# A change to a kernel

A Trainium2 kernel in raw Bass. Each change is traced through the code before it is run; then its result is given, and at the end why.

## The inputs

From the reference program:

~~~python
D_MODEL = 1024
BATCH = 1
SEQ = 512
DEPTH = 2
GRID_W = 64
CTX_LEN = 256
N_MIXERS = 3
RMS_EPS = 1e-6
CONV_WIDTH = 3
HGRN_HEADS = 8
HGRN_HEAD_DIM = D_MODEL // HGRN_HEADS
HGRN_CHUNK = 32
S5_GROUP = 16
S5_GROUPS = D_MODEL // S5_GROUP
S5_STATE = 64
S5_MIN_STEP = 1e-3
S5_MAX_STEP = 1e-1
S5_CLIP = 1e-4
PEER_HEADS = 8
PEER_NKEYS = 128
PEER_EXPERTS = PEER_NKEYS * PEER_NKEYS
PEER_QDIM = 256
PEER_HALF = PEER_QDIM // 2
PEER_TOPK = 16
PEER_BLOCK = 128
PEER_V_SCALE = 0.5
kernel_name = 'hybrid_conv_hgrn2_s5_peer_dit'
_drawn_inputs = setup_inputs
def setup_inputs(seed: int = 0) -> dict:
    key = jax.random.key(seed)
    ks = iter(jax.random.split(key, 40))
    nrm = lambda shape, scale: scale * jax.random.normal(next(ks), shape, jnp.float32)
    n_a, n_b, n_c = (_n_layers_of(kk) for kk in range(N_MIXERS))
    D = D_MODEL
    inv = D ** -0.5
    G, P, GC = S5_GROUPS, S5_STATE, S5_GROUP
    lam_im0 = math.pi * jnp.arange(P, dtype=jnp.float32)
    return {
        'x': nrm((BATCH, SEQ, D), 1.0),
        'c': nrm((BATCH, D), 1.0),
        'ctx': nrm((BATCH, CTX_LEN, D), 1.0),
        'c_ctx': nrm((D,), 1.0),
        'ada_w': nrm((DEPTH, D, 6 * D), 0.5 * inv),
        'ada_b': nrm((DEPTH, 6 * D), 0.02),
        'norm1_g': 1.0 + nrm((DEPTH, D), 0.02),
        'norm2_g': 1.0 + nrm((DEPTH, D), 0.02),
        'conv_w_in': nrm((n_a, D, 3 * D), inv),
        'conv_k': nrm((n_a, CONV_WIDTH, D), CONV_WIDTH ** -0.5),
        'conv_w_out': nrm((n_a, D, D), inv),
        'hgrn_w_in': nrm((n_b, D, 5 * D), inv),
        'hgrn_lb': nrm((DEPTH, 2, D), 0.1),
        'hgrn_norm_g': 1.0 + nrm((n_b, D), 0.02),
        'hgrn_w_out': nrm((n_b, D, D), inv),
        's5_lambda_re': -0.5 + nrm((n_c, 2, G, P), 0.01),
        's5_lambda_im': lam_im0 + nrm((n_c, 2, G, P), 0.01),
        's5_log_step': jax.random.uniform(next(ks), (n_c, 2, G), jnp.float32, math.log(S5_MIN_STEP), math.log(S5_MAX_STEP)),
        's5_b_re': nrm((n_c, G, P, GC), (2 * GC) ** -0.5),
        's5_b_im': nrm((n_c, G, P, GC), (2 * GC) ** -0.5),
        's5_c_re': nrm((n_c, 2, G, GC, P), (2 * P) ** -0.5),
        's5_c_im': nrm((n_c, 2, G, GC, P), (2 * P) ** -0.5),
        's5_d': nrm((n_c, D), 1.0),
        's5_w_glu': nrm((n_c, D, 2 * D), inv),
        'peer_w_q': nrm((DEPTH, D, PEER_HEADS * PEER_QDIM), inv),
        'peer_keys': nrm((DEPTH, PEER_HEADS, 2, PEER_NKEYS, PEER_HALF), PEER_HALF ** -0.5),
        'peer_u': nrm((DEPTH, PEER_EXPERTS, D), inv),
        'peer_v': nrm((DEPTH, PEER_EXPERTS, D), PEER_V_SCALE),
        'final_g': 1.0 + nrm((D,), 0.02),
    }
def setup_inputs(seed=0):
    import zlib
    import numpy as np
    out = dict(_drawn_inputs(seed))
    spreads = {}
    factors = {'ctx': 8.0,
     'c_ctx': 8.0,
     'norm1_g': 2.881,
     'norm2_g': 26.456,
     'hgrn_lb': 8.0,
     'hgrn_norm_g': 42.514,
     'final_g': 2.717}
    for name, (base, spread) in spreads.items():
        noise = np.random.default_rng([zlib.crc32(name.encode()), seed]).standard_normal(out[name].shape)
        drawn = base * np.exp(spread * noise) if base else spread * noise
        out[name] = __import__('jax').numpy.asarray(drawn.astype(out[name].dtype))
    for name, factor in factors.items():
        out[name] = (out[name] * factor).astype(out[name].dtype)
    return out
~~~

## The kernel

This version passes the check below. Parts that the changes do not touch are left out, as marked.

~~~python
from contextlib import ExitStack
import concourse.bass as bass
from concourse import mybir
from concourse.alu_op_type import AluOpType as ALU
ACT = mybir.ActivationFunctionType
# ... lines 6 to 11 stand in the diff
KC = D // P
SEQ, CTX = 512, 256
TOK = SEQ + CTX
GRID_W = 64
HEADS = 8
TOPK = 16
NKEYS = 128
LISTS = 2 * HEADS
CHUNK = 32
XCH = SEQ // CHUNK
CCH = CTX // CHUNK
NCH = XCH + CCH
EPS = 1e-6
LOWEST = -3.0e38
RAW = 4
SPLIT = 2
STAGE_T = 32
# ... lines 29 to 38 stand in the diff
class Trunk:
    def __init__(self, nc, ctx, a):
        self.nc, self.a = nc, a
        def sb(name, shape, dt=F32):
            return ctx.enter_context(nc.sbuf_tensor(name, shape, dt))
        def sem(name):
            return ctx.enter_context(nc.semaphore(name))
        self.own = []
# ... lines 47 to 51 left out
        self.raw = sb("w_raw", [P, RAW, D])
        self.w_hi = sb("w_hi", [P, SPLIT, D], F32R)
        self.w_lo = sb("w_lo", [P, SPLIT, D], F32R)
        self.ident = sb("ident", [P, P])
        self.ones = sb("ones", [P, P])
        self.iota = sb("iota", [P, P])
# ... lines 58 to 62 left out
        self.psum = ctx.enter_context(nc.psum_tensor("psum", [P, 8, 512], F32))
        self.raw_in = [sem(f"raw_in{i}") for i in range(RAW)]
        self.raw_at = [0] * RAW
        self.rows_in = [sem(f"rows_in{i}") for i in range(max(UBUF, *VBUF))]
        self.rows_at = [0] * len(self.rows_in)
        self.hi_done = sem("w_hi_done")
        self.lo_done = sem("w_lo_done")
        self.tile_done = sem("tile_product_done")
# ... lines 71 to 76 stand in the diff
    def retire(self):
        with self.nc.Block() as block:
            @block.gpsimd
            def _(pool):
                for s in self.own:
                    pool.sem_clear(s)
        self.own = []
        self.own_ctx.close()
    def settle(self, eng):
        eng.sem_inc(self.settled, 1)
    def load(self, sp, src, i, slot, n_raw, turn):
        sp.wait_ge(self.lo_done, i + (self.tiles + RAW - n_raw + 1))
        sp.dma_start(self.raw[:, slot, :], src).then_inc(self.raw_in[slot], 16)
    def hi(self, act, i, slot, s, turn):
        act.wait_ge(self.raw_in[slot], turn * 16 + (self.raw_at[slot] + 16))
        act.wait_ge(self.tile_done, i + (self.tiles + 1))
        act.activation(self.w_hi[:, s, :], self.raw[:, slot, :], ACT.Copy).then_inc(self.hi_done, 1)
    def lo(self, pool, i, slot, s):
        pool.wait_ge(self.hi_done, i + (self.tiles + 1))
        pool.tensor_tensor(self.w_lo[:, s, :], self.raw[:, slot, :], self.w_hi[:, s, :].bitcast(F32),
                           ALU.subtract).then_inc(self.lo_done, 1)
    def context_h(self, scope, tag):
        self.hc_hi = scope.enter_context(self.nc.sbuf_tensor("hc_hi" + tag, [P, KC, CTX], F32R))
        self.hc_lo = scope.enter_context(self.nc.sbuf_tensor("hc_lo" + tag, [P, KC, CTX], F32R))
    def moving(self, tokens):
        x = [(self.h_hi[:, :, 0:min(tokens, SEQ)], self.h_lo[:, :, 0:min(tokens, SEQ)])]
        return x + ([(self.hc_hi[:], self.hc_lo[:])] if tokens == TOK else [])
    def product(self, pe, i, s, moving, ks=range(KC)):
        if ks[0] == 0:
            pe.wait_ge(self.lo_done, i + (self.tiles + RAW + 1))
            pe.wait_ge(self.acc_free[s], i // 2 + (self.tiles // 2 + 1))
        for k in ks:
# ... lines 109 to 115 stand in the diff
        if ks[-1] == KC - 1:
            last.then_inc(self.tile_done, 1)
# ... lines 118 to 124 stand in the diff
    def end_stage(self, n, n_raw):
        self.tiles += n
        for s in range(n_raw):
            self.raw_at[s] += 16 * n // n_raw
def norm_scales(t, dve, layer, done):
    for n in range(2):
        at = 24 * n + KC
        dve.scalar_tensor_tensor(out=t.gs[:, layer, n], in0=t.mod[:, layer, :, at:at + KC], scalar=1.0,
                                 in1=t.gains[:, 2 * n + layer].unsqueeze(1).to_broadcast([P, 2, KC]),
                                 op0=ALU.add, op1=ALU.mult).then_inc(done, 1)
def stage_setup(t):
    nc, a = t.nc, t.a
    with ExitStack() as ctx:
        sb = lambda n, s, d=F32: ctx.enter_context(nc.sbuf_tensor(n, s, d))
# ... lines 139 to 145 left out
        row = sb("mod_row", [2, 6 * D])
        aw = sb("ada_w", [P, 3, KC, 512])
        small_in, x_in = t.sem("small_in"), t.sem("x_in")
        aw_in = [t.sem(f"ada_in{i}") for i in range(3)]
        const_done, id_zero = t.sem("const_done"), t.sem("id_zero")
        silu_done, row_mm, row_out = t.sem("silu_done"), t.sem("row_mm"), t.sem("row_out")
        flipped, mod_done, lb_step, lb_exp = t.sem("flipped"), t.sem("mod_done"), t.sem("lb_step"), t.sem("lb_exp")
        N = 6 * D // 512
        with nc.Block() as block:
            @block.sync
            def _(sp):
# ... lines 157 to 160 left out
                with sp.Fori(0, N // 3) as q:
                    for s in range(3):
                        sp.wait_ge(row_mm, q * 3 + (s + 1))
                        sp.dma_start(aw[:, s], a["ada_w"][bass.ds(q * 3 + s, 1)].rearrange(
# ... lines 165 to 169 left out
            def _(pool):
                pool.memset(t.ident[:], 0.0).then_inc(id_zero, 1)
# ... lines 172 to 180 left out
            def _(act):
# ... lines 182 to 185 left out
                with act.Fori(0, N // 2) as q:
                    for s in range(2):
                        act.wait_ge(row_mm, q * 2 + (3 + s + 1))
                        act.activation(row[:, bass.ds(q * 1024 + s * 512, 512)], t.psum[0:2, s, :],
                                       ACT.Copy).then_inc(row_out, 1)
            @block.tensor
            def _(pe):
                pe.sem_inc(row_mm, 3)
                pe.sem_inc(row_out, 2)
                pe.sem_inc(t.lo_done, RAW)
                pe.sem_inc(t.tile_done, SPLIT)
                for x in range(2):
                    pe.sem_inc(t.acc_free[x], 1)
# ... lines 199 to 213 left out
            def _(dve):
# ... lines 215 to 217 left out
                dve.tensor_tensor(lbr[:], lbr[:], lbm[:].unsqueeze(1).to_broadcast([P, 2, 2, KC]),
                                  ALU.subtract).then_inc(lb_step, 1)
# ... lines 220 to 239 left out
def stage_norm(t, layer, n, tokens):
# ... lines 241 to 245 left out
    with ExitStack() as ctx:
        sb = lambda nm, s, d=F32: ctx.enter_context(nc.sbuf_tensor(nm + tag, s, d))
# ... lines 248 to 254 left out
        xn_done, hi_done, lo_done = (t.sem(s + tag) for s in ("xn_", "hi_", "lo_"))
        stored = t.sem("stored" + tag) if final else None
        h_hi, h_lo = (t.h_hi, t.hc_hi), (t.h_lo, t.hc_lo)
        shift = lambda k, c: t.mod[:, layer, c, 24 * n + k:24 * n + k + 1]
        with nc.Block() as block:
            @block.scalar
            def _(act):
# ... lines 262 to 266 left out
                act.activation(rs[:], t.acc(0, tokens), ACT.Sqrt, bias=t.eps[:],
                               scale=1.0 / D).then_inc(root, 1)
# ... lines 269 to 326 left out
def stage_conv(t, y_hi, y_lo):
    nc = t.nc
    T = TOK
    n = 3 * KC
    BODY = 12
    ADA_SLOTS = 6
    ADA = 48 * BODY // n
    with ExitStack() as ctx:
        sb = lambda nm, s, d=F32: ctx.enter_context(nc.sbuf_tensor(nm, s, d))
# ... lines 336 to 342 left out
        product = sb("ada_product", [P, D])
        dots = sb("ada_dots", [P, 2, ADA])
# ... lines 345 to 351 left out
        with nc.Block() as block:
# ... lines 353 to 399 left out
            def _(dve):
# ... lines 401 to 405 left out
                def ada(q, j):
# ... lines 407 to 409 left out
                    row = aw[:, j % ADA_SLOTS]
# ... lines 411 to 505 left out
def stage_rank(t, layer, tokens, top, top_i, h_tok):
    nc = t.nc
    blocks = tokens // P
    n, BODY = LISTS, 4
    tag = f"r{layer}"
    with ExitStack() as ctx:
        sb = lambda nm, s, d=F32: ctx.enter_context(nc.sbuf_tensor(nm + tag, s, d))
# ... lines 513 to 519 left out
        S = SPARSE[layer]
# ... lines 521 to 524 left out
        with nc.Block() as block:
# ... lines 526 to 538 left out
            def _(pe):
                pe.wait_ge(k_in, 16)
                def turn_h(pe):
# ... lines 542 to 568 left out
            def _(act):
                act.sem_inc(s_done, 1)
                act.sem_inc(taken, 2)
                def query(c, i):
                    t.wait_product(act, c)
                    act.wait_ge(s_mm, c + 1)
                    act.activation(qT[:, i % 2], t.acc(i % SPLIT, tokens),
                                   ACT.Copy).then_inc(q_done, 1)
                    act.wait_ge(q_done, c + 1)
                    act.sem_inc(t.acc_free[i % SPLIT], 1)
                def score(c, i):
# ... lines 580 to 586 left out
                    act.wait_ge(s_cp, (c + 1) * ((blocks + 3) // 4))
                    act.sem_inc(s_done, 1)
                act.sem_inc(s_mm, 2)
                for i in range(SPLIT):
                    t.hi(act, i, i % RAW, i % SPLIT, 0)
                for s in range(S):
                    act.wait_ge(h_turned, s + 1)
                    act.activation(h_tok[:, s], t.psum[:, 6:8, :].rearrange("p b n -> p (b n)"),
                                   ACT.Copy).then_inc(h_tok_done, 1)
# ... lines 596 to 607 left out
            def _(dve):
                for s in range(S):
                    t0 = tokens - (S - s) * P
                    hi, lo = (t.hc_hi, t.hc_lo) if t0 >= SEQ else (t.h_hi, t.h_lo)
                    at = slice(t0 % SEQ, t0 % SEQ + P)
                    dve.tensor_tensor(h_sum[:, s], hi[:, :, at].bitcast(F32), lo[:, :, at].bitcast(F32),
                                      ALU.add).then_inc(h_sum_done, 1)
                with dve.Fori(0, n // BODY) as q:
                    for i in range(BODY):
# ... lines 617 to 620 left out
                        for b in range(blocks):
                            dve.max(t8[:, s, b, 0], sc[:, s, b]).then_inc(rank, 1)
                        dve.wait_ge(rank, c * (5 * blocks) + blocks)
                        t.settle(dve)
                        for b in range(blocks):
                            dve.max_index(i8[:, s, b, 0], t8[:, s, b, 0], sc[:, s, b]).then_inc(rank, 1)
                        dve.wait_ge(rank, c * (5 * blocks) + 2 * blocks)
                        t.settle(dve)
                        for b in range(blocks):
                            dve.match_replace(sc[:, s, b], t8[:, s, b, 0], sc[:, s, b], LOWEST).then_inc(rank, 1)
                        dve.wait_ge(rank, c * (5 * blocks) + 3 * blocks)
                        t.settle(dve)
                        for b in range(blocks):
                            dve.max(t8[:, s, b, 1], sc[:, s, b]).then_inc(rank, 1)
                        dve.wait_ge(rank, c * (5 * blocks) + 4 * blocks)
                        t.settle(dve)
                        for b in range(blocks):
                            dve.max_index(i8[:, s, b, 1], t8[:, s, b, 1], sc[:, s, b]).then_inc(rank, 1)
                        dve.wait_ge(rank, c * (5 * blocks) + 5 * blocks)
                        dst = lambda x: x[:, :, bass.ds(c, 1), :].rearrange("p b a k -> p b (a k)")
                        dve.tensor_copy(dst(top), t8[:, s].rearrange("p b a k -> p b (a k)")).then_inc(taken_v, 1)
                        dve.tensor_copy(dst(top_i), i8[:, s].rearrange("p b a k -> p b (a k)")).then_inc(taken_v, 1)
                        dve.wait_ge(taken_v, c * 2 + 2)
                        dve.sem_inc(taken, 1)
        t.end_stage(n, RAW)
def stage_gates(t, layer, tokens, top, top_i, h_tok, idx, weight, g_dram, act_dram):
    nc = t.nc
    S = SPARSE[layer]
# ... lines 649 to 726 stand in the diff
                    between()
                    flat = lambda h: cand[:, h].rearrange("p a b -> p (a b)")
                    for part in range(2):
                        o = 8 * part
                        t.settle(dve)
                        for h in range(HEADS):
                            last = dve.max(best[:, h, o:o + 8], flat(h))
                        step(last)
                        between()
                        t.settle(dve)
                        for h in range(HEADS):
                            last = dve.max_index(pos[:, h, o:o + 8], best[:, h, o:o + 8], flat(h))
                        step(last)
                        between()
                        if part == 0:
                            t.settle(dve)
                            for h in range(HEADS):
                                last = dve.match_replace(flat(h), best[:, h, 0:8], flat(h), LOWEST)
                            step(last)
                            between()
                    pf = pos[:].rearrange("p h k -> p (h k)")
                    dve.tensor_single_scalar(half_u[:, 0], pf, 4, ALU.logical_shift_right)
                    step(dve.tensor_single_scalar(half_u[:, 1], pf, 15, ALU.bitwise_and))
                    dve.tensor_copy(topf[:], top_i[:, b])
                    step(dve.tensor_copy(half[:], half_u[:]))
# ... lines 752 to 757 stand in the diff
                            bc(t.iota[:, 0:K].unsqueeze(1).unsqueeze(1), [P, HEADS, K, K]), ALU.is_equal))
                        between()
                        step(dve.tensor_tensor(pick[:], pick[:], bc(tf[:, :, c, :].unsqueeze(2), [P, HEADS, K, K]),
                                               ALU.mult))
# ... lines 762 to 854 stand in the diff
                    act.sem_inc(stored[x], 16)
                    act.sem_inc(spilled[x], 16)
                def ahead(c):
                    t.wait_product(act, c)
                    if c + SPLIT < NKEYS:
                        t.hi(act, c + SPLIT, (c + SPLIT) % RAW, c % SPLIT, (c + SPLIT) // RAW)
                    act.wait_ge(spilled[c % 2], 16 * (c // 2 + 1))
# ... lines 862 to 867 stand in the diff
                        act.wait_ge(stored[s % 2], 16 * (s // 2 + 1))
                    act.wait_ge(g_mm, g + 1)
                    act.activation(stage[:, s % 2, :, 4 * x:4 * x + 4],
                                   t.psum[:, 4 + g % 2, :].rearrange("p (t j) -> p j t", j=NKEYS),
                                   ACT.Copy).then_inc(g_cp, 1)
# ... lines 873 to 925 stand in the diff
    nc = t.nc
    S = SPARSE[layer]
    Td = tokens - S * P
    NB = VBUF[layer]
    tag = f"e{layer}"
    n = NKEYS
    last_q = n // QUAD - 1
    A = 4
    with ExitStack() as ctx:
        sb = lambda nm, s, d=F32: ctx.enter_context(nc.sbuf_tensor(nm + tag, s, d))
        gt = sb("gt", [P, 2, QUAD * Td])
        act_f = sb("act_f", [P, A, Td])
# ... lines 938 to 941 left out
        g_in = t.sem("g_in" + tag)
        act_in = [t.sem(f"act_in{x}{tag}") for x in range(A)]
        v_in, v_at = t.rows_in, list(t.rows_at)
        gated, ahi_done, alo_done = (t.sem(x + tag) for x in ("gated", "ahi_done", "alo_done"))
        v_used, sum_zero, turned, out_done = (t.sem(x + tag) for x in ("v_used", "sum_zero", "turned", "out_done"))
        with nc.Block() as block:
            @block.sync
            def _(sp):
                def act_load(c, x):
                    sp.wait_ge(alo_done, c + 1)
                    sp.dma_start(act_f[:, x], act_dram[bass.ds(c, 1)].rearrange("a p x -> p (a x)")).then_inc(
                        act_in[x], 16)
                def quad_load(q):
                    sp.wait_ge(gated, q * QUAD + 1)
                    sp.dma_start(gt[:, bass.ds(q % 2, 1), :].rearrange("p a x -> p (a x)"),
                                 g_dram[bass.ds(q, 1)].rearrange("a i n x -> i (a n x)")).then_inc(g_in, 16)
                def quad(q, more):
                    for i in range(QUAD):
                        c = q * QUAD + i
# ... lines 961 to 965 left out
                        if more:
                            t.load(sp, t.a[f"peer_v{layer}"][bass.ds(c + RAW, 1)].rearrange("a p n -> p (a n)"),
                                   c + RAW, i, RAW, None)
                sp.sem_inc(alo_done, A)
                sp.sem_inc(gated, QUAD + 1)
# ... lines 971 to 977 left out
            def _(pool):
                rows = t.a[f"peer_v{layer}"].rearrange("j i d -> (j i) d")
                pool.memset(acc[:], 0.0).then_inc(sum_zero, 1)
                for d in range(S * n):
                    if d >= NB:
                        pool.wait_ge(v_used, S + d - NB + 1)
                    pool.indirect_dma_start(
                        out=vbuf[:, d % NB], out_offset=None, in_=rows,
                        in_offset=bass.IndirectOffsetOnAxis(ap=idx[:, d % S, d // S:d // S + 1], axis=0)).then_inc(
                            v_in[d % NB], 16)
            @block.tensor
            def _(pe):
                def quad(q, begin, end):
                    for i in range(QUAD):
                        c, s = q * QUAD + i, i % 2
                        pe.wait_ge(alo_done, c + (A + 1))
                        pe.wait_ge(t.lo_done, c + (t.tiles + RAW + 1))
# ... lines 995 to 1006 left out
                for s in range(S):
# ... lines 1008 to 1011 left out
                    last.then_inc(turned, 1)
            @block.scalar
            def _(act):
                def high(c, i):
                    act.wait_ge(gated, c + (QUAD + 2))
                    act.wait_ge(t.tile_done, c + (t.tiles + 1))
                    act.activation(a_hi[:, i % 2], act_f[:, i % A], ACT.Copy).then_inc(ahi_done, 1)
# ... lines 1019 to 1033 left out
            def _(dve):
                def gate(q, c, i, x):
# ... lines 1036 to 1041 left out
                def low(c, x):
                    dve.wait_ge(ahi_done, c + 1)
                    dve.tensor_tensor(a_lo[:, x % 2], act_f[:, x], a_hi[:, x % 2].bitcast(F32),
                                      ALU.subtract).then_inc(alo_done, 1)
                def add_row(q, c, i, s):
                    slot = (i * S + s) % NB
                    turn = 16 * (QUAD * S // NB)
# ... lines 1049 to 1089 left out
def stage_hgrn(t, y):
# ... lines 1091 to 1102 left out
    with ExitStack() as ctx:
        sb = lambda nm, s, d=F32: ctx.enter_context(nc.sbuf_tensor(nm, s, d))
# ... lines 1105 to 1124 left out
        S = {x: t.sem("h_" + x) for x in names}
# ... lines 1126 to 1136 left out
        with nc.Block() as block:
# ... lines 1138 to 1144 left out
            def _(pool):
# ... lines 1146 to 1167 left out
                def lo(q, j):
                    t.lo(pool, q * BODY + j, j % N_RAW, j % SPLIT)
                def turn(q, u, more):
                    if more:
                        for i in range(PER if more == 1 else PER - SPLIT):
                            lo(q, PER * (u + 1) + SPLIT + i)
# ... lines 1174 to 1177 left out
            def _(pe):
# ... lines 1179 to 1231 left out
                def turn(q, u, more):
                    h = q * 2 + u
                    nxt = lambda i: tile(q, u + 1, i) if more else None
                    nxt(0)
                    to_tokens(h, 0)
                    nxt(1)
                    for d in range(2):
                        to_tokens(h, d + 1)
                        scores(h, d)
                    if more:
                        at = (q, u + 1)
                        tile(*at, 2, range(KC // 2))
                        steps = [(i, k) for i in range(2, 5) for k in range(KC)][KC // 2:-KC // 2]
                        parts = [steps[x * len(steps) // 5:(x + 1) * len(steps) // 5] for x in range(5)]
                        key_values(h, [[(at + (i,), [k]) for i, k in part] for part in parts])
                    else:
                        key_values(h, None)
                    output(h)
                    if more:
                        tile(*at, 4, range(KC // 2, KC))
                    pe.wait_ge(S["osq"], h + 1)
                    pe.matmul(bank(2), t.ones[:], osq, start=True, stop=True).then_inc(S["osum"], 1)
# ... lines 1254 to 1260 left out
            def _(act):
                def hi(q, j):
                    t.hi(act, q * BODY + j, j % N_RAW, j % SPLIT, q * (BODY // N_RAW) + j // N_RAW)
                def evac(q, u, i, more=1):
# ... lines 1265 to 1267 left out
                    T = TOK if i < 3 else SEQ
# ... lines 1269 to 1287 left out
                def turn(q, u, more):
                    h = q * 2 + u
                    nxt = lambda i: evac(q, u + 1, i, more) if more else None
                    for d in range(2):
                        act.wait_ge(S["b_done"], h * 2 + (d + 1))
                        act.wait_ge(S["d2"], h * 2 + (d + 1))
                        act.activation(e[d][:], e[d][:], ACT.Exp).then_inc(S["d2_exp"], 1)
                        act.wait_ge(S["d1"], h * 2 + (d + 1))
                        act.activation(km[d][:], qm[d][:], ACT.Exp, scale=-1.0).then_inc(S["d1_exp"], 1)
                        act.wait_ge(S["d1_exp"], h * 4 + (2 * d + 1))
                        act.activation(qm[d][:], qm[d][:], ACT.Exp).then_inc(S["d1_exp"], 1)
                    for d in range(2):
                        act.activation(qd[d][:], b[d][:, 0:SEQ], ACT.Exp).then_inc(S["b_exp"], 1)
                        act.activation(dc[d][:].unsqueeze(2), av(b[d])[:, :, LAST[d]:LAST[d] + 1],
                                       ACT.Exp).then_inc(S["dc_done"], 1)
                    nxt(0)
                    copy_tokens(h, 0)
                    nxt(1)
                    copy_tokens(h, 1)
                    copy_tokens(h, 2)
                    if more:
                        logs(h + 1)
                    nxt(2)
                    act.wait_ge(S["qd_done"], h * 2 + 2)
                    nxt(3)
                    act.wait_ge(S["o_mm"], h + 1)
                    act.activation(o, t.psum[:, 7], ACT.Copy).then_inc(S["o_cp"], 1)
                    act.wait_ge(S["o_cp"], h + 2)
                    act.activation(osq, o, ACT.Square).then_inc(S["osq"], 1)
                    nxt(4)
                    act.wait_ge(S["osum"], h + 1)
                    act.activation(orn, t.psum[:, 6], ACT.Sqrt, bias=t.eps[:], scale=1.0 / P).then_inc(S["oroot"], 1)
# ... lines 1320 to 1327 left out
            def _(dve):
# ... lines 1329 to 1342 left out
                def turn(q, u, more):
# ... lines 1344 to 1359 left out
                    for r in range(ROWS):
                        rows = slice(r * CHUNK, (r + 1) * CHUNK)
# ... lines 1362 to 1377 left out
                    at = 0
# ... lines 1379 to 1411 left out
def stage_split(t, y):
    nc = t.nc
    hi_done, lo_done = t.sem("y_hi_done"), t.sem("y_lo_done")
# ... lines 1415 to 1426 left out
def hybrid_trunk(nc, a):
    with ExitStack() as ctx:
        t = Trunk(nc, ctx, a)
        dense = [T - S * P for T, S in zip((TOK, SEQ), SPARSE)]
        g_dram = [nc.dram_tensor(f"gates{i}", [GROUPS, P, T // STAGE_T, QUAD * STAGE_T], F32, kind="Internal").ap()
                  for i, T in enumerate(dense)]
        act_dram = [nc.dram_tensor(f"acts{i}", [NKEYS, P, T], F32, kind="Internal").ap() for i, T in enumerate(dense)]
        stage_setup(t)
        for layer, tokens in enumerate((TOK, SEQ)):
# ... lines 1436 to 1449 left out
            with ExitStack() as pick:
                S = SPARSE[layer]
                sb = lambda n, s, d=F32: pick.enter_context(nc.sbuf_tensor(f"{n}{layer}", s, d))
                idx, weight = sb("expert_idx", [P, S, P], U32), sb("expert_weight", [P, S, P])
                with ExitStack() as lists:
                    sb = lambda n, s, d=F32: lists.enter_context(nc.sbuf_tensor(f"{n}{layer}", s, d))
                    h_tok = sb("h_tok", [P, S, D])
# ... lines 1457 to 1467 left out
def kernel(**inputs):
# ... lines 1469 to 1475 left out
    def tiles(w):
# ... lines 1477 to 1514 left out
~~~

## The check

Each version is built for the chip and then run in the instruction-level simulator with its race detector on. The run must end, and the outputs must be finite and agree with the reference within bounds. A version can fail by a data race, a semaphore race, a deadlock, NaN or inf, wrong values, a read of memory that it has not written, or a refusal by the build. The simulator fills memory that was never written with NaN and refuses most reads of bytes that still belong to an earlier tile.

## Change 1, to the kernel above

~~~diff
--- before.py
+++ after.py
@@ -6,6 +6,7 @@
 AX = mybir.AxisListType
 F32 = mybir.dt.float32
 F32R = mybir.dt.float32r
+BF16 = mybir.dt.bfloat16
 U32 = mybir.dt.uint32
 P = 128
 D = 1024
@@ -29,10 +30,8 @@
 QUAD = 4
 GROUPS = NKEYS // QUAD
 SPARSE = (2, 1)
-LEAD = (16, 8)
-PRE = (12, 16)
-OH_BODY = ((2, 4), (6, 8))
-UBUF = 6
+LEAD = (16, 20)
+UBUF = 5
 VBUF = (8, 4)
 def banks(tokens):
     return [(t0, min(512, tokens - t0)) for t0 in range(0, tokens, 512)]
@@ -71,6 +70,7 @@
         self.acc_free = [sem(f"acc_free{x}") for x in range(2)]
         self.settled = sem("settled")
         self.tiles = 0
+        self.wide = 2
     def sem(self, name):
         self.own.append(self.own_ctx.enter_context(self.nc.semaphore(name)))
         return self.own[-1]
@@ -109,7 +109,7 @@
             wh = self.w_hi[:, s, k * P:(k + 1) * P]
             wl = self.w_lo[:, s, k * P:(k + 1) * P]
             for n, (hi, lo) in enumerate(moving):
-                out = self.psum[:, 2 * s + n, 0:hi.shape[2]]
+                out = self.psum[:, self.wide * s + n, 0:hi.shape[2]]
                 pe.matmul(out, wh, hi[:, k], start=(k == 0), stop=False)
                 pe.matmul(out, wh, lo[:, k], start=False, stop=False)
                 last = pe.matmul(out, wl, hi[:, k], start=False, stop=(k == KC - 1))
@@ -118,7 +118,7 @@
     def wait_product(self, eng, i):
         eng.wait_ge(self.tile_done, i + (self.tiles + SPLIT + 1))
     def acc(self, s, tokens):
-        return self.psum[:, 2 * s:2 * s + 2, :].rearrange("p b n -> p (b n)")[:, 0:tokens]
+        return self.psum[:, self.wide * s:self.wide * s + self.wide, :].rearrange("p b n -> p (b n)")[:, 0:tokens]
     def count_rows(self, n, slots):
         for x in range(slots):
             self.rows_at[x] += 16 * len(range(x, n, slots))
@@ -649,78 +649,118 @@
     blocks = tokens // P
     dense = blocks - S
     Td = dense * P
-    lead, pre = LEAD[layer], PRE[layer]
+    lead = LEAD[layer]
     per = (NKEYS - lead) // dense
-    body, groups = OH_BODY[layer]
-    gap = body * KC // groups
-    rounds = (per - pre) // body
     GB = P // 4
-    assert lead + dense * per == NKEYS and pre + rounds * body == per and rounds * groups == GB
+    gap = per * KC // GB
+    assert lead + dense * per == NKEYS and per * KC == gap * GB
     tag = f"g{layer}"
     K = TOPK
     STAGES, STAGE_G = P // STAGE_T, STAGE_T // 4
+    EQ, OJ = 3, 2
     dots = S * P
     moving = t.moving(Td)
+    t.wide = 1
     with ExitStack() as ctx:
         sb = lambda nm, s, d=F32: ctx.enter_context(nc.sbuf_tensor(nm + tag, s, d))
         cand = sb("cand", [P, HEADS, K, K])
-        pick = sb("pick", [P, HEADS, K, K])
+        pick = cand
         best = sb("best", [P, HEADS, K])
         pos = sb("pos", [P, HEADS, K], U32)
         half_u = sb("half_u", [P, 2, HEADS * K], U32)
         half = sb("half", [P, 2, HEADS * K])
         topf = sb("topf", [P, LISTS, K])
-        sel = sb("sel", [P, 3, HEADS * K])
+        sel = sb("sel", [P, 4, HEADS * K])
         ex = sb("ex", [P, HEADS, K])
         den = sb("den", [P, HEADS])
-        selT = sb("selT", [P, 3, P])
-        oi = sb("oi", [P, 8, P])
-        oj = sb("oj", [P, 8, P])
+        gate_T = sb("gate_T", [P, 2, 2, P])
+        eq_i = sb("eq_i", [P, EQ, 4, P], F32R)
+        eq_j = sb("eq_j", [P, EQ, 4, P], BF16)
+        oj = sb("oj", [P, OJ, 2, 4, P], F32R)
         stage = sb("stage", [P, 2, NKEYS, STAGE_T])
         act_f = sb("act_g", [P, 2, Td])
         ubuf = sb("u_rows", [P, UBUF, D])
         pre_act = sb("pre_act", [P, S, P])
+        h_row = t.psum[:, 2:4, :]
         gelu_done = t.sem("gelu_done" + tag)
         spilled = [t.sem(f"spilled{x}{tag}") for x in range(2)]
-        dv, ex_in, ex_done = (t.sem(x + tag) for x in ("dv", "ex_in", "ex_done"))
-        sel_T, selT_cp, oh_ready, g_mm, g_cp = (t.sem(x + tag) for x in ("sel_T", "selT_cp", "oh_ready", "g_mm", "g_cp"))
+        dv, ex_in, ex_done, h_ready = (t.sem(x + tag) for x in ("dv", "ex_in", "ex_done", "h_ready"))
+        sel_ready, sel_T, oh_ready, oj_ready = (t.sem(x + tag) for x in ("sel_ready", "sel_T", "oh_ready", "oj_ready"))
+        g_mm, g_cp = (t.sem(x + tag) for x in ("g_mm", "g_cp"))
         stored = [t.sem(f"stored{x}{tag}") for x in range(2)]
         idx_done, u_used, pre_gelu = (t.sem(x + tag) for x in ("idx_done", "u_used", "pre_gelu"))
         u_in, u_at = t.rows_in, list(t.rows_at)
-        DV = 1 + 5 + 2 + 1 + 2 * 3 + 3 + 1
-        def first(b):
-            return lead + b * per
-        def groups_in(c):
-            r = (c - lead) % per - pre
-            if c < lead or r < 0:
-                return []
-            b, at = (c - lead) // per, r // body * groups
-            return [b * GB + at + x for x in range(groups) if (x * gap + gap // 2) // KC == r % body]
+        END = NKEYS * KC
+        def start(b):
+            return (lead + b * per) * KC
+        def at(g):
+            return start(g // GB) + g % GB * gap + gap // 2
+        group_at = {at(g): g for g in range(dense * GB)}
+        turn_at = {start(b) - 12: b for b in range(dense)}
+        order = [(lead * KC // 2, True, 0), (lead * KC - 14, False, 0)]
+        for b in range(1, max(dense, S)):
+            order += [(start(b - 1) + per * KC // 3 * 2 // (2 if b < dense else 1), True, b)] if b < S else []
+            order += [(start(b) - 16, False, b)] if b < dense else []
+        def dots_by(p):
+            p0 = lead * KC // 2 + 16
+            return max(0, min(dots, dots * (p - p0) // (END - 16 - p0)))
+        turn_h = [next(p for p in range(END) if dots_by(p) >= P * s) for s in range(1, S)]
+        def on_pool(c):
+            return c < lead or c % 2
         with nc.Block() as block:
             @block.vector
             def _(dve):
                 bc = lambda ap, shape: ap.to_broadcast(shape)
-                steps, low, dotted = [0], [0], [0]
+                steps, here, dotted, turned = [0], [0], [0], [0]
                 def step(ins):
                     steps[0] += 1
                     ins.then_inc(dv, 1)
                     dve.wait_ge(dv, steps[0])
-                def lows(upto):
-                    while low[0] < min(upto, NKEYS):
-                        c = low[0]
+                def low(c):
+                    if c < NKEYS and not on_pool(c):
+                        dve.wait_ge(t.lo_done, c + (t.tiles + RAW))
                         t.lo(dve, c, c % RAW, c % SPLIT)
-                        low[0] += 1
                 def dots_to(upto):
-                    while dotted[0] < min(upto, dots):
+                    while dotted[0] < upto:
                         d = dotted[0]
                         s, r = d // P, d % P
+                        if r == 0:
+                            dve.wait_ge(h_ready, s + 1)
                         dve.wait_ge(u_in[d % UBUF], u_at[d % UBUF] + 16 * (d // UBUF + 1))
-                        row = ubuf[:, d % UBUF]
-                        dve.scalar_tensor_tensor(out=row, in0=row, scalar=1.0, in1=h_tok[:, s], op0=ALU.mult,
+                        row = ubuf[:, d % UBUF].rearrange("p (b n) -> p b n", b=2)
+                        dve.scalar_tensor_tensor(out=row, in0=row, scalar=1.0, in1=h_row, op0=ALU.mult,
                                                  op1=ALU.mult,
                                                  accum_out=pre_act[:, s, r:r + 1]).then_inc(u_used, 1)
                         dotted[0] += 1
-                def select(b, between):
+                def sel_in(b):
+                    dve.wait_ge(sel_T, b + 1)
+                    if b >= 2:
+                        dve.wait_ge(oj_ready, (b - 1) * GB)
+                    step(dve.tensor_copy(gate_T[:, b % 2].rearrange("p c x -> p (c x)"),
+                                         t.psum[:, 6 + b % 2, 2 * P:4 * P]))
+                def one_hots(g):
+                    b, r = g // GB, g % GB * 4
+                    if g % GB == 0:
+                        sel_in(b)
+                    if g >= EQ:
+                        dve.wait_ge(g_mm, g - EQ + 1)
+                        dve.wait_ge(oj_ready, g - EQ + 1)
+                    for c, eq in ((0, eq_i), (1, eq_j)):
+                        x = t.psum[:, 6 + b % 2, c * P + r:c * P + r + 4]
+                        last = dve.tensor_tensor(eq[:, g % EQ], bc(t.iota[:].unsqueeze(1), [P, 4, P]),
+                                                 bc(x.unsqueeze(2), [P, 4, P]), ALU.is_equal)
+                    last.then_inc(oh_ready, 1)
+                def advance(upto):
+                    while here[0] < min(upto, END):
+                        p = here[0]
+                        if p % KC == 0:
+                            low(p // KC + 1)
+                        if p + 14 in group_at:
+                            one_hots(group_at[p + 14])
+                        if p % 2:
+                            dots_to(dots_by(p))
+                        here[0] += 1
+                def select(b, sparse, between):
                     tb = top[:, b].rearrange("p (h c) k -> p h c k", c=2)
                     step(dve.tensor_tensor(cand[:], bc(tb[:, :, 0, :].unsqueeze(3), [P, HEADS, K, K]),
                                            bc(tb[:, :, 1, :].unsqueeze(2), [P, HEADS, K, K]), ALU.add))
@@ -752,6 +792,8 @@
                     step(dve.tensor_tensor(ex[:], best[:], bc(best[:, :, 0:1], [P, HEADS, K]), ALU.subtract))
                     dve.sem_inc(ex_in, 1)
                     tf = topf[:].rearrange("p (h c) k -> p h c k", c=2)
+                    if turned[0]:
+                        dve.wait_ge(sel_T, turned[0])
                     for c in range(2):
                         step(dve.tensor_tensor(
                             pick[:], bc(half[:, c].rearrange("p (h k) -> p h k", k=K).unsqueeze(3), [P, HEADS, K, K]),
@@ -762,93 +804,60 @@
                         between()
                         step(dve.tensor_reduce(sel[:, c].rearrange("p (h k) -> p h k", k=K), pick[:], AX.X, ALU.add))
                         between()
-                    dve.wait_ge(ex_done, (b + S) % blocks + 1)
+                    return sparse
+                for n, (end, sparse, b) in enumerate(order):
+                    begin, calls = here[0], [0]
+                    def between():
+                        calls[0] += 1
+                        advance(begin + (end - begin) * calls[0] // 13)
+                    select(dense + b if sparse else b, sparse, between)
+                    dve.wait_ge(ex_done, n + 1)
                     step(dve.tensor_reduce(den[:], ex[:], AX.X, ALU.add))
                     step(dve.reciprocal(den[:], den[:]))
-                    gate = sel[:, 2] if b < dense else weight[:, b - dense]
+                    gate = weight[:, b] if sparse else ex[:].rearrange("p h k -> p (h k)")
                     step(dve.tensor_tensor(gate.rearrange("p (h k) -> p h k", k=K), ex[:],
                                            bc(den[:].unsqueeze(2), [P, HEADS, K]), ALU.mult))
-                def one_hots(g):
-                    b, r0 = g // GB, g % GB * 4
-                    if g >= 2:
-                        dve.wait_ge(g_mm, g - 1)
-                    for r in range(r0, r0 + 4):
-                        col = lambda c: selT[:, c, r:r + 1]
-                        dve.tensor_scalar(oi[:, r % 8], t.iota[:], col(0), None, ALU.is_equal)
-                        last = dve.tensor_scalar(oj[:, r % 8], t.iota[:], col(1), col(2), ALU.is_equal, ALU.mult)
-                    last.then_inc(oh_ready, 1)
-                lows(1)
-                for s in range(S):
-                    end = lead * (s + 1) // S
-                    begin, calls = lead * s // S, [0]
-                    def between():
-                        calls[0] += 1
-                        lows(2 + begin + (end - begin) * calls[0] // 12)
-                    select(dense + s, between)
-                    step(dve.scalar_tensor_tensor(out=idx[:, s], in0=sel[:, 1], scalar=float(NKEYS), in1=sel[:, 0],
-                                                  op0=ALU.mult, op1=ALU.add))
-                    dve.sem_inc(idx_done, 1)
-                    lows(2 + end - 1)
-                early = dots // dense * pre // per // 2
-                for b in range(dense):
-                    d0, d1 = dots * b // dense, dots * (b + 1) // dense
-                    calls = [0]
-                    def between():
-                        calls[0] += 1
-                        lows(first(b) + 1 + pre * calls[0] // 13)
-                        dots_to(d0 + early * calls[0] // 12)
-                    select(b, between)
-                    lows(first(b) + pre)
-                    dve.wait_ge(sel_T, b + 1)
-                    if b:
-                        dve.wait_ge(g_mm, b * GB)
-                    step(dve.tensor_copy(selT[:], t.psum[:, 6, 0:3 * P].rearrange("p (c x) -> p c x", x=P)))
-                    dve.sem_inc(selT_cp, 1)
-                    d2, n = d0 + early, per - pre
-                    lows(first(b) + pre + 1)
-                    for x in range(n):
-                        c = first(b) + pre + x
-                        mine = groups_in(c)
-                        for y, g in enumerate(mine):
-                            one_hots(g)
-                            dots_to(d2 + ((d1 - d2) * (2 * x + y)) // (2 * n))
-                        lows(c + 2)
-                        dots_to(d2 + (d1 - d2) * (x + 1) // n)
-                    dots_to(d1)
-                lows(NKEYS)
+                    if sparse:
+                        step(dve.scalar_tensor_tensor(out=idx[:, b], in0=sel[:, 1], scalar=float(NKEYS),
+                                                      in1=sel[:, 0], op0=ALU.mult, op1=ALU.add))
+                        dve.sem_inc(idx_done, 1)
+                    else:
+                        step(dve.tensor_copy(sel[:, 2].bitcast(F32R), gate))
+                        step(dve.tensor_tensor(sel[:, 3].bitcast(F32R), gate, sel[:, 2], ALU.subtract))
+                        dve.sem_inc(sel_ready, 1)
+                        turned[0] += 1
+                    advance(end)
+                advance(END)
+                dots_to(dots)
                 for s in range(S):
                     dve.wait_ge(pre_gelu, s + 1)
                     step(dve.tensor_tensor(weight[:, s], weight[:, s], pre_act[:, s], ALU.mult))
             @block.tensor
             def _(pe):
-                pe.sem_inc(g_cp, 2)
-                pe.sem_inc(selT_cp, 1)
-                up = lambda c, s, ks=range(KC): t.product(pe, c, s, moving, ks)
-                with pe.Fori(0, lead // 2) as q:
-                    for i in range(2):
-                        up(q * 2 + i, i)
-                with pe.Fori(0, dense) as b:
-                    with pe.Fori(0, pre // 2) as q:
-                        for i in range(2):
-                            up(b * per + q * 2 + (lead + i), i)
-                    pe.wait_ge(dv, b * (DV) + (S * DV + DV - 1))
-                    pe.wait_ge(selT_cp, b + 1)
-                    for c in range(3):
-                        last = pe.transpose(t.psum[:, 6, c * P:(c + 1) * P], sel[:, c], t.ident[:])
+                def turn(b):
+                    pe.wait_ge(sel_ready, b + 1)
+                    if b >= 2:
+                        pe.wait_ge(oh_ready, (b - 1) * GB)
+                    for c in range(4):
+                        last = pe.transpose(t.psum[:, 6 + b % 2, c * P:(c + 1) * P], sel[:, c], t.ident[:])
                     last.then_inc(sel_T, 1)
-                    with pe.Fori(0, rounds) as r:
-                        for i in range(body):
-                            for k in range(KC):
-                                if (i * KC + k) % gap == gap // 2:
-                                    x = (i * KC + k) // gap
-                                    u = x % 2
-                                    pe.wait_ge(oh_ready, b * GB + r * groups + (x + 1))
-                                    pe.wait_ge(g_cp, b * GB + r * groups + (x + 1))
-                                    for j in range(4):
-                                        last = pe.matmul(t.psum[:, 4 + u, j * P:(j + 1) * P], oi[:, 4 * u + j],
-                                                         oj[:, 4 * u + j], start=True, stop=True)
-                                    last.then_inc(g_mm, 1)
-                                up(b * per + r * body + (lead + pre + i), i % 2, [k])
+                def group(g):
+                    pe.wait_ge(oj_ready, g + 1)
+                    if g >= 2:
+                        pe.wait_ge(g_cp, g - 1)
+                    for j in range(4):
+                        for x in range(2):
+                            last = pe.matmul(t.psum[:, 4 + g % 2, j * P:(j + 1) * P], eq_i[:, g % EQ, j],
+                                             oj[:, g % OJ, x, j], start=(x == 0), stop=(x == 1))
+                    last.then_inc(g_mm, 1)
+                for c in range(NKEYS):
+                    for k in range(KC):
+                        p = c * KC + k
+                        if p in turn_at:
+                            turn(turn_at[p])
+                        if p in group_at:
+                            group(group_at[p])
+                        t.product(pe, c, c % SPLIT, moving, [k])
             @block.scalar
             def _(act):
                 for x in range(2):
@@ -862,6 +871,16 @@
                     act.activation(act_f[:, c % 2], t.acc(c % SPLIT, Td), ACT.Gelu).then_inc(gelu_done, 1)
                     act.wait_ge(gelu_done, c + 1)
                     act.sem_inc(t.acc_free[c % SPLIT], 1)
+                def scale_group(g):
+                    act.wait_ge(oh_ready, g + 1)
+                    if g >= OJ:
+                        act.wait_ge(g_mm, g - OJ + 1)
+                    b, r = g // GB, g % GB * 4
+                    for j in range(4):
+                        for x in range(2):
+                            last = act.activation(oj[:, g % OJ, x, j], eq_j[:, g % EQ, j], ACT.Copy,
+                                                  scale=gate_T[:, b % 2, x, r + j:r + j + 1])
+                    last.then_inc(oj_ready, 1)
                 def store_group(g):
                     s, x = g // STAGE_G, g % STAGE_G
                     if x == 0:
@@ -873,53 +892,82 @@
                 def exps(n):
                     act.wait_ge(ex_in, n + 1)
                     act.activation(ex[:], ex[:], ACT.Exp).then_inc(ex_done, 1)
+                def h_copy(s):
+                    if s:
+                        act.wait_ge(u_used, s * P)
+                    act.activation(h_row, h_tok[:, s].rearrange("p (b n) -> p b n", b=2),
+                                   ACT.Copy).then_inc(h_ready, 1)
                 for i in range(SPLIT):
                     t.hi(act, i, i, i, 0)
-                exp_at = [lead * (s + 1) // S - 2 for s in range(S)] + [first(b) + pre - 4 for b in range(dense)]
-                for c in range(NKEYS):
-                    for n, at in enumerate(exp_at):
-                        if at == c:
-                            exps(n)
-                    for g in groups_in(c):
+                h_copy(0)
+                exp_at = {end - 6: n for n, (end, _, _) in enumerate(order)}
+                for p in range(END):
+                    if p in exp_at:
+                        exps(exp_at[p])
+                    if p in turn_h:
+                        h_copy(turn_h.index(p) + 1)
+                    if p + 8 in group_at:
+                        scale_group(group_at[p + 8])
+                    if p - 2 in group_at:
+                        store_group(group_at[p - 2])
+                    if p % KC == KC - 1:
+                        ahead(p // KC)
+                for g in range(dense * GB):
+                    if at(g) + 2 >= END:
                         store_group(g)
-                    ahead(c)
                 for s in range(S):
                     act.wait_ge(u_used, (s + 1) * P)
                     act.activation(pre_act[:, s], pre_act[:, s], ACT.Gelu).then_inc(pre_gelu, 1)
             @block.gpsimd
             def _(pool):
                 rows = t.a[f"peer_u_rows{layer}"].rearrange("j i d -> (j i) d")
-                for d in range(dots):
-                    if d % P == 0:
-                        pool.wait_ge(idx_done, d // P + 1)
-                    if d >= UBUF:
-                        pool.wait_ge(u_used, d - UBUF + 1)
-                    pool.indirect_dma_start(
-                        out=ubuf[:, d % UBUF], out_offset=None, in_=rows,
-                        in_offset=bass.IndirectOffsetOnAxis(ap=idx[:, d // P, d % P:d % P + 1], axis=0)).then_inc(
-                            u_in[d % UBUF], 16)
+                asked = 0
+                for c in range(NKEYS):
+                    if on_pool(c):
+                        pool.wait_ge(t.lo_done, c + (t.tiles + RAW))
+                        t.lo(pool, c, c % RAW, c % SPLIT)
+                    upto = dots if c == NKEYS - 1 else dots_by(c * KC) + UBUF
+                    if c * KC < lead * KC // 2 + 8:
+                        upto = 0
+                    while asked < min(dots, upto):
+                        d = asked
+                        if d % P == 0:
+                            pool.wait_ge(idx_done, d // P + 1)
+                        if d >= UBUF:
+                            pool.wait_ge(u_used, d - UBUF + 1)
+                        pool.indirect_dma_start(
+                            out=ubuf[:, d % UBUF], out_offset=None, in_=rows,
+                            in_offset=bass.IndirectOffsetOnAxis(ap=idx[:, d // P, d % P:d % P + 1],
+                                                                axis=0)).then_inc(u_in[d % UBUF], 16)
+                        asked += 1
             @block.sync
             def _(sp):
                 def load(c):
                     name, x = ("peer_u", c) if c < NKEYS else ("peer_v", c - NKEYS)
                     t.load(sp, t.a[f"{name}{layer}"][x], c, c % RAW, RAW, None)
+                def store(g):
+                    s = g // STAGE_G
+                    sp.wait_ge(g_cp, g + 1)
+                    sp.dma_start(g_dram[:, :, s].rearrange("g i x -> i g x"),
+                                 stage[:, s % 2].rearrange("p (g j) t -> p g (j t)", j=QUAD)).then_inc(stored[s % 2], 16)
                 for i in range(RAW):
                     load(i)
-                for c in range(NKEYS):
-                    for g in groups_in(c):
-                        if g % STAGE_G == STAGE_G - 1:
-                            s = g // STAGE_G
-                            sp.wait_ge(g_cp, g + 3)
-                            sp.dma_start(g_dram[:, :, s].rearrange("g i x -> i g x"),
-                                         stage[:, s % 2].rearrange("p (g j) t -> p g (j t)", j=QUAD)).then_inc(
-                                             stored[s % 2], 16)
-                    sp.wait_ge(gelu_done, c + 1)
-                    sp.dma_start(act_dram[c], act_f[:, c % 2]).then_inc(spilled[c % 2], 16)
-                    load(c + RAW)
+                for p in range(END):
+                    g = group_at.get(p - 4, 0)
+                    if g % STAGE_G == STAGE_G - 1:
+                        store(g)
+                    if p % KC == KC - 1:
+                        c = p // KC
+                        sp.wait_ge(gelu_done, c + 1)
+                        sp.dma_start(act_dram[c], act_f[:, c % 2]).then_inc(spilled[c % 2], 16)
+                        load(c + RAW)
+                if at(dense * GB - 1) + 4 >= END:
+                    store(dense * GB - 1)
                 n = dense * STAGES
                 for x in range(2):
                     sp.wait_ge(spilled[x], 16 * (NKEYS // 2 + 1))
                     sp.wait_ge(stored[x], 16 * (n // 2 + 1))
+        t.wide = 2
         t.count_rows(dots, UBUF)
         t.end_stage(NKEYS, RAW)
 def stage_experts(t, layer, tokens, idx, weight, g_dram, act_dram):
~~~

### Trace

1. The diff, hunk by hunk.
 - Header: adds `BF16`. `LEAD` becomes (16, 20), `PRE` and `OH_BODY` go, `UBUF` goes from 6 to 5.
 - `Trunk`: adds `self.wide = 2`. `product` and `acc` index PSUM by `self.wide * s`.
 - `stage_gates` set-up: `wide = 1`, `pick = cand`, `sel` with 4 rows, `gate_T`, `eq_i` (F32R), `eq_j` (BF16), `oj` (F32R), `h_row` on banks 2-3, new semaphores `h_ready`, `sel_ready`, `oj_ready`. The schedule becomes positions `p` (tile * 8 + k).
 - Vector: `low`, `dots_to`, `sel_in`, `one_hots`, `advance`, and a loop over `order`.
 - Tensor: `turn`, `group`, and a flat loop over p.
 - Scalar: `scale_group`, `h_copy`, `exps` at `end - 6`.
 - GpSimd: takes part of the `lo` work and paces its row gathers.
 - Sync: `store(g)` at `p - 4`.

2. Constants, layer 0: blocks 6, S 2, dense 4, Td 512, per 28, gap 224/32 = 7, END 1024. `start(b)` = 128, 352, 576, 800. Layer 1: dense 3, Td 384, per 36, gap 288/32 = 9, `start` = 160, 448, 736. Both asserts hold. `order` for layer 0 is (64,T,0), (114,F,0), (202,T,1), (336,F,1), (560,F,2), (784,F,3): six entries, one per block.

3. PSUM. With `wide` 1, products use banks 0-1 (512 or 384 columns, at most one bank), `h_row` 2-3, groups 4-5, transposes 6-7 (4 x 128 fp32 = one 2 KiB bank). `moving(Td)` has one entry, so `n` is 0 and bank 2 is never a product's. Is bank 6 rewritten by `turn(2)` while Vector reads it? `pe.wait_ge(oh_ready, (b - 1) * GB)` waits for all 32 one-hot groups of block 0, whose `sel_in` copy precedes them with its own wait. Closed.

4. Space and operands. Per partition: `pick` -8 KiB, `oi`/old `oj` -8, `ubuf` -4, `eq_i` +6, `eq_j` +3, new `oj` +8, `gate_T` against `selT` +0.5, `sel` +0.5. The net is -2 KiB. `one_hots` has one PSUM tensor input (`x`) beside SBUF `iota`, within the limit of one PSUM tensor input that the Trainium skill states in "PSUM — Partial Sum Buffer". `scale=gate_T[...]` is a [P, 1] SBUF operand. GpSimd touches only SBUF. The group matmul pairs F32R with F32R.

5. `lo_done` is now raised by GpSimd and Vector. Can the two increments swap? Each side waits `t.lo_done, c + (t.tiles + RAW)` before `lo(c)`, so increment c follows increment c - 1 to completion. In layer 0 Vector handles even c from 16 up (in layer 1 from 20 up), at p = 8(c - 1). Closed.

6. Gather pacing. At tile c GpSimd asks up to `dots_by(8c) + 5`, the last row needing `u_used` of `dots_by(8c)`. Vector reaches that at p = 8c + 1, and its `low(c + 1)` at p = 8c needs from GpSimd only `lo(c)`, which GpSimd issues before those gathers. At p0 = 80 the first gather follows `idx_done` 1. The second h row is copied at p = 544, after `u_used` 128, which Vector raises from its position-544 neighbourhood. No cycle arises from this pair alone.

7. `pick = cand`: the last readers of the candidates are the second `max`/`max_index` rounds, each closed by `step`. `sel` is overwritten only after `dve.wait_ge(sel_T, turned[0])`. `ex` is written by Scalar between `ex_in` and `ex_done`. Closed.

8. How far has Vector advanced when it reaches `dve.wait_ge(ex_done, n + 1)`? The `between()` calls in `select`: one after the candidate add; three in part 0; two in part 1; three for each of two c. That is 12. So Vector has done `advance(begin + (end - begin) * 12 // 13)`, and the rest, `advance(end)`, comes only after the wait.

9. What must Scalar pass to reach `exps(n)` at p = end - 6? Every `scale_group` at p <= end - 7, hence every group with at(g) <= end + 1. Each begins `act.wait_ge(oh_ready, g + 1)`, and Vector issues that one-hot at position at(g) - 14. Does Vector always hold enough lead? Trips follow.

10. n = 0 and 1: no group has at(g) below 131; ends 64 and 114 need none. n = 2: begin 114, end 202. Vector reaches 114 + 88*12//13 = 195, so positions up to 194, groups up to at = 208. Scalar needs at <= 203. Fine.

11. n = 3: begin 202, end 336. Vector reaches 202 + 134*12//13 = 325, positions up to 324, groups up to 338. Scalar needs at <= 337; the last such group is at 334, issued at position 320. Fine. `exps(3)` runs, `sel_ready` becomes 2, and Tensor's `turn(1)` at 340 proceeds.

12. n = 4: begin 336, end 560. Vector reaches 336 + 224*12//13 = 336 + 206 = 542, so its last position is 541. Block 1's groups stand at 355 + 7r; r = 29, g = 61, stands at 558. Its `one_hots` belongs to position 544, which Vector has not issued. Scalar meets `scale_group(61)` at p = 550, before `exps(4)` at p = 554, and waits for `oh_ready` >= 62. Vector has issued groups through g = 60 (at 551, position 537), so `oh_ready` stands at 61.

13. Can anything break this? Vector waits for `ex_done` >= 5, which only `exps(4)` on Scalar raises. Scalar waits for `oh_ready` 62, which only Vector's `advance(560)`, after that wait, raises. The only `oh_ready` increment is in `one_hots`, the only `ex_done` increment in `exps`, and neither gets an initial increment in the printed stage. Each engine runs its own instruction stream, and a later instruction cannot pass the blocked wait. This is a cycle on every schedule.

14. Some later trips have the same gap. n = 5: Vector reaches 766, group at 782 needs position 768, Scalar wants it at 774 before 778. Layer 1, n = 2: begin 146, end 432, Vector reaches 146 + 264 = 410; the group at 164 + 9*29 = 425 needs position 411, and Scalar wants it at 417 before 426.

15. Tail of the stores: layer 0's last group at 1020 is copied at p = 1022 and stored after the loop because 1024 >= END; layer 1's at 1019 is stored at p = 1023, not again. Sound, but never reached.

16. Weighing: banks, operands, space and the shared `lo_done` close. The cycle between `ex_done` 5 and `oh_ready` 62 in layer 0's third dense selection is certain on any timing, and nothing met earlier fails. The forecast is a hang in `stage_gates` of layer 0.

Verdict before the run: it deadlocks (chance of passing: 4 in 100).

### Result

The version deadlocked.

~~~text
DeadlockException: Deadlock detected!
simulate(): machine quiescent with 12 timeline(s) still parked — deadlock:
  Core 0: ACT waits for DVE, DVE waits for ACT.
  The program has branches, so an instruction said to be still to come may never run.
  Core 0: ACT is stuck at I-11643 (Activation, kernel.py:898): u_usedg0 (Sem194) is 127 and must be >= 128. DVE I-5004 (TensorScalarPtr, kernel.py:731) would add 1, but comes 9 instructions after I-4988, where DVE is stuck; 128 more instructions would add to it.
  Core 0: DVE is stuck at I-4988 (TensorReduce, kernel.py:815): ex_doneg0 (Sem183) is 4 and must be >= 5. ACT I-11667 (Activation, kernel.py:894) would add 1, but comes 17 instructions after I-11643, where ACT is stuck; 1 more instruction would add to it.
  Core 0: SP is stuck at I-14478 (DMACopy, kernel.py:962): gelu_doneg0 (Sem178) is 68 and must be >= 69
~~~

## Trying a fix

Steps 12 and 13 found the short lead: Vector stops after position 541 at ex_doneg0 >= 5. Scalar parks earlier than scale_group(61): h_copy(1) at 544 wants u_usedg0 128, due at Vector position 545; dots_by(541) gives 127. Vector must issue positions through end - 6 before that wait, supplying both.

~~~diff
--- before.py
+++ after.py
@@ -812,4 +812,5 @@
                         advance(begin + (end - begin) * calls[0] // 13)
                     select(dense + b if sparse else b, sparse, between)
+                    advance(end - 5)
                     dve.wait_ge(ex_done, n + 1)
                     step(dve.tensor_reduce(den[:], ex[:], AX.X, ALU.add))
~~~

Scalar's work before exps at end - 6 needs one-hots only through end - 13 and dots through end - 6. The added positions cover both in both layers. A low at position p needs Scalar only through p - 1, at most end - 7, and sel_in lies beyond the new limit, so no reverse cycle arises from these two. No space or count changes. A race or wrong value in work never reached remains the main risk. Chance of passing: 82 in 100.

The patched version passed the check.

The run confirms the reordered Vector work in the simulator; the patched version was not run on a chip. It cures the cycle and gives up only running those positions after the gate work. Corrections: "Vector must issue positions through end - 6": the failing trip needs 545. "sel_in lies beyond the new limit" holds for the next block's only.

## Why change 1 failed

A call pinned to a position also waits for everything its engine meets earlier, so the other engine must supply its part of all that before waiting on the call. Before the change, `groups_in` gave no group during the first `pre` tiles of a block, where the exponential stood, and Vector read `h_tok` directly. The Trainium skill's overview has engines synchronise only through semaphores, so a chip would hang too (not run).

The trace in hindsight. The forecast was right, by the right Vector wait but the wrong Scalar one. Steps 8 and 12 decided it: Vector stops at 541 before `ex_done` 5.

Step 13, "Scalar waits for `oh_ready` 62": it waits for `u_used` 128 in `h_copy(1)` at p = 544, so p = 550 in step 12 is never reached. The slip begins in step 9, which names only `scale_group` among the calls that Scalar passes before `exps(n)` and leaves out `h_copy`. Step 16, "nothing met earlier fails": Scalar meets the `u_used` wait of `h_copy(1)` before the `oh_ready` 62 wait that the step names, and never passes it.

Step 6, "At p0 = 80 the first gather": the condition `c * KC < lead * KC // 2 + 8` lets gathers start at c = 9, p = 72. The same step met the 544 copy, yet closed it without the `ex_done` wait.

The cycles of step 14 recount correctly. In the patched version Vector issues positions through 778 and 426 before those waits, which takes in the missing 768 and 411.

To carry over. When one engine's work is spread over positions and another's call is pinned to a position, list every wait the second engine meets before that call, copies included, and check that whatever each needs from the first, directly or through a third engine, comes before the first's own wait on the call.
